# A change to a kernel

A Trainium2 kernel in raw Bass. Each change is traced through the code before it is run; then its result is given, and at the end why.

## The inputs

From the reference program:

~~~python
D_MODEL = 1024
BATCH = 1
SEQ = 512
DEPTH = 2
CHUNK = 64
N_META = 16
Q_BLOCK = 128
EPS = 1e-5
N_A_LAYERS = DEPTH // 2
N_B_LAYERS = DEPTH - N_A_LAYERS
DIFF_HEAD_DIM = 64
DIFF_HEADS = D_MODEL // (2 * DIFF_HEAD_DIM)
DIFF_V_DIM = 2 * DIFF_HEAD_DIM
ROPE_THETA = 500000.0
ROT_DIM = DIFF_HEAD_DIM // 4
MLA_HEADS = D_MODEL // 64
MLA_NOPE = 64
MLA_ROPE = 32
MLA_V = 64
Q_LORA = 3 * D_MODEL // 8
KV_LORA = D_MODEL // 4
MLA_ROPE_THETA = 10000.0
D_FF = 128 * ((8 * D_MODEL // 3 + 127) // 128)
CONV_W = 3
DEPTH_2 = 1
CONV_WIDTH = D_MODEL
CONV_K = 3
HEAD_DIM = 64
N_Q_HEADS = 8
N_KV_HEADS = 2
GQA_GROUP = N_Q_HEADS // N_KV_HEADS
WINDOW = 128
BLOCK = WINDOW
ROPE_THETA_2 = 10000.0
Q_WIDTH = N_Q_HEADS * HEAD_DIM
KV_WIDTH = N_KV_HEADS * HEAD_DIM
D_FF_2 = 2816
FFN_CONV_K = 3
IN_SIZES = (CONV_WIDTH, CONV_WIDTH, CONV_WIDTH, Q_WIDTH, KV_WIDTH, KV_WIDTH, D_MODEL, D_MODEL)
IN_WIDTH = sum(IN_SIZES)
IN_SPLITS = tuple(int(c) for c in np.cumsum(IN_SIZES)[:-1])
def setup_inputs(seed=0):
    out = dict(first_inputs(seed))
    for name, value in second_inputs(seed + 1).items():
        if name != "x":
            out[name + "_2"] = value
    return out
def setup_inputs(seed=0):
    import zlib
    import numpy as np
    out = dict(_drawn_inputs(seed))
    spreads = {}
    factors = {'kv_norm': 8.0,
     'kv_a_norm': 8.0,
     'b_attn_norm': 8.0,
     'b_q_a_norm': 8.0,
     'ffn_conv_b': 7.058,
     'norm_mix_w_2': 2.924,
     'b_attn_out_2': 44.136,
     'sinks_2': 43.346,
     'norm_ffn_w_2': 13.546,
     'ffn_conv_b_2': 18.775,
     'norm_final_w_2': 8.3,
     'b_in_2': 3.637}
    for name, (base, spread) in spreads.items():
        noise = np.random.default_rng([zlib.crc32(name.encode()), seed]).standard_normal(out[name].shape)
        drawn = base * np.exp(spread * noise) if base else spread * noise
        out[name] = __import__('jax').numpy.asarray(drawn.astype(out[name].dtype))
    for name, factor in factors.items():
        out[name] = (out[name] * factor).astype(out[name].dtype)
    return out
~~~

## The kernel

This version passes the check below. Parts that the changes do not touch are left out, as marked.

~~~python
from contextlib import ExitStack
import numpy as np
import concourse.bass as bass
from concourse import mybir
F32 = mybir.dt.float32
F32R = mybir.dt.float32r
I32 = mybir.dt.int32
ALU = mybir.AluOpType
ACT = mybir.ActivationFunctionType
AX = mybir.AxisListType
P = 128
D = 1024
KD = D // P
META = 16
SEQ = 512
T1 = META + SEQ
T2 = SEQ
T3 = SEQ + 4
CH = T1 // 2
# ... lines 20 to 24 left out
KKV = 2
KQ = 3
FF = 2816 // P
GROUPS = (8, 8, 6)
HB = 8
HW = HB * P
LO_CUTS = 4
# ... lines 32 to 39 left out
J_DD = J_F0 + FFN_HALVES
# ... lines 41 to 69 left out
N_A, N_SUB, N_F0, N_DD, N_KV, N_KQ, N_BO, N_FIN1, N_MIX, N_F2, N_FIN2 = 0, 1, 9, 10, 11, 12, 13, 14, 15, 16, 17
ACC = {N_F0: 1, N_DD: 10, N_KV: 19, N_KQ: 20, N_BO: 22, N_FIN1: 31, N_MIX: 40, N_F2: 49, N_FIN2: 58}
SQ = {N_A: 0, N_SUB: 8, N_F0: 16, N_DD: 24, N_KV: 32, N_KQ: 34, N_BO: 37, N_FIN1: 45, N_MIX: 53, N_F2: 61, N_FIN2: 69}
# ... lines 73 to 134 left out
def program(nc, x_t, stream, params, positions, out):
    tabs_dram = nc.inline_tensor(rotary_tables(), "rotary_tables").ap()
    consts_dram = nc.inline_tensor(shape_constants(), "shape_constants").ap()
    with ExitStack() as ctx:
        def sb(name, shape, dt=F32):
            return ctx.enter_context(nc.sbuf_tensor(name, shape, dt))
        def sem(name):
            return ctx.enter_context(nc.semaphore(name))
# ... lines 143 to 148 left out
        g_hi = sb("g_hi", [P, KD, T1], F32R)
        g_lo = sb("g_lo", [P, KD, T1], F32R)
        par = sb("par", [P, NPAR])
        cst = sb("cst", [P, 3 * P + 2])
        ones = sb("ones", [P, P])
        sum_hi, sum_lo = g_hi[:, KD - 1, :], g_lo[:, KD - 1, :]
        small = sb("small", [P, 128])
        acc = sb("acc", [P, T1])
        r = sb("r", [P, T1])
        sq = sb("sq", [P, 2, T1])
# ... lines 159 to 246 left out
        eps = small[:, 33:34]
# ... lines 248 to 260 left out
        ps = ctx.enter_context(nc.psum_tensor("ps", [P, 8, 512], F32))
# ... lines 262 to 270 left out
        lo_ready = sem("lo_ready")
        half_done = sem("half_done")
# ... lines 273 to 294 left out
        tile_taken = sem("tile_taken")
        sq_ready = sem("sq_ready")
        sum_hi_done = sem("sum_hi_done")
        sum_parts = sem("sum_parts")
        acc_step = sem("acc_step")
        ss_ready = sem("ss_ready")
        ln_done = sem("ln_done")
        r_ready = sem("r_ready")
# ... lines 303 to 305 left out
        g_ready = sem("g_ready")
# ... lines 307 to 352 left out
        o2_taken = sem("o2_taken")
        mix_step = sem("mix_step")
        mix_start = sem("mix_start")
        merge_step = sem("merge_step")
        gain_c_made = sem("gain_c_made")
        factor_step = sem("factor_step")
        h2_ready = sem("h2_ready")
        fin_ready = sem("fin_ready")
        fin_pool = sem("fin_pool")
# ... lines 362 to 367 stand in the diff
            return [(0, 0, T2)] if T == T2 else [(0, 0, T // 2), (1, T // 2, T // 2)]
        def result(j, T):
            b = 2 * (j % 2)
            return ps[:, b, 0:T2] if T == T2 else ps[:, b:b + 2, 0:T // 2]
        def cut(ap, T):
            return ap if T == T2 else ap.rearrange("p (c n) -> p c n", c=2)
        def tok(T):
            return slice(T1 - T, T1)
        def pcol(name, i=0):
            return par[:, PAR[name] + i:PAR[name] + i + 1]
        UNITS = 5
        def unit(idx):
            t = 4 - idx
            nq = P if t else META
            return t, nq, (META + P * (t - 1) if t else 0)
        def s_base(idx, m):
            return (2 + 2 * m) * 512 + 512 - (0 if idx else META)
# ... lines 385 to 388 left out
        def scores_b(idx):
            at_ = (3 * 512 - META, 2 * 512, 4 * 512, 4 * 512 + 272, 4 * 512 + 416)[idx]
            t, nq, _ = unit(idx)
            return flat[0:nq, at_:at_ + META + P * t]
# ... lines 393 to 404 left out
        def rows_b(h):
            return slice(64 * (h % 2), 64 * (h % 2) + 64)
        def rope_rows_b(h):
            return slice(0, ROPE) if h % 2 else slice(NOPE, QB)
        def piece_end(piece):
            if closes_half(piece):
                return half_done, J_P + half_of(piece) + 1
# ... lines 412 to 415 left out
        SPLITS = {N_F0: 0 + 1, N_BO: 0 + 2, N_F2: 0 + 3}
        block = ctx.enter_context(nc.Block())
        @block.sync
        def _(sp):
            def load_half(j, i=0):
                wait(sp, lo_ready, j - 3 + 4 * i)
                sp.dma_start(w_raw[:, j % 4, :], stream[j + 4 * i]).then_inc(raw_loaded[j % 4], 16)
            for j in range(4):
                sp.dma_start(h[:, 2 * j:2 * j + 2, :], x_t[:, 2 * j:2 * j + 2, :]).then_inc(x_loaded[j], 16)
                if j == 0:
                    load_half(0)
            for j in range(1, 4):
                load_half(j)
            with sp.Fori(0, HALVES // 4 - 1) as i:
                for j in range(4, 8):
# ... lines 431 to 441 stand in the diff
            def lo_part(j, i=0):
                pool.wait_ge(hi_ready, j + 1 + 4 * i)
                wait(pool, half_done, j - 3 + 4 * i)
                for c in range(0, HW, HW // LO_CUTS):
                    cols = slice(c, c + HW // LO_CUTS)
                    last = nc.gpsimd.tensor_tensor(w_lo[:, j % 4, cols], w_raw[:, j % 4, cols],
                                                   w_hi[:, j % 4, cols].bitcast(F32), ALU.subtract)
                last.then_inc(lo_ready, 1)
            nc.gpsimd.memset(v_meta[:, :, :], 0.0)
            nc.gpsimd.memset(pt_meta[:, :, :], 0.0)
            nc.gpsimd.memset(prob[:, :, :, :], 0.0).then_inc(blocks_clear, 1)
            for j in range(4):
                lo_part(j)
            with pool.Fori(0, HALVES // 4 - 1) as i:
                for j in range(4, 8):
                    lo_part(j, i)
# ... lines 458 to 467 stand in the diff
                s, c = j % 4, slice(b * P, (b + 1) * P)
                nc.tensor.matmul(out_ap, w_hi[:, s, c], xh[:, k, cols], start=first, stop=False)
                nc.tensor.matmul(out_ap, w_hi[:, s, c], xl[:, k, cols], start=False, stop=False)
                return nc.tensor.matmul(out_ap, w_lo[:, s, c], xh[:, k, cols], start=False, stop=last)
            def tile(j, tl, blocks, xh, xl, T, ready, i=0, first=0):
                pe.wait_ge(lo_ready, j + 1 + 4 * i)
                wait(pe, tile_taken, tl - 1 + 4 * i)
                for bank, t0, n in chunks(T):
                    for b in range(blocks):
                        if ready and not bank:
                            pe.wait_ge(ready[0], ready[1] + b + 1)
                        last = passes(ps[:, 2 * (j % 2) + bank, 0:n], j, b, xh, xl, b,
                                      slice(first + t0, first + t0 + n), b == 0, b == blocks - 1)
                last.then_inc(half_done, 1)
            def pair_blocks(j, tl, m, n, blocks, xh, xl, T, ready, b0=0, b1=KD):
                bank, t0, width = chunks(T)[n]
                if not n and not b0:
                    pe.wait_ge(lo_ready, j + m + 1)
                    wait(pe, tile_taken, tl + m - 1)
                for b in range(b0, min(b1, blocks - 1)):
                    if not m:
                        pe.wait_ge(ready[0], ready[1] + b + 1)
                    passes(ps[:, 2 * ((j + m) % 2) + bank, 0:width], j + m, b, xh, xl, b, slice(t0, t0 + width),
                           b == 0, False)
            def tile_pair(j, tl, blocks, xh, xl, T, ready, begun=False):
# ... lines 493 to 496 left out
                pe.wait_ge(ready[0], ready[1] + blocks)
                for m in range(2):
# ... lines 499 to 502 left out
                    last.then_inc(half_done, 1)
            def tiles(j, tl, n, blocks, xh, xl, T, ready, after_first=None, paired=False, begun=False, T_odd=None):
                done = 0
                def one(m, i=0):
                    Tm = T_odd if T_odd and m % 2 else T
                    tile(j + m, tl + m, blocks, xh, xl, Tm, ready, i, T - Tm)
                if paired:
                    tile_pair(j, tl, blocks, xh, xl, T, ready, begun)
                    done = 2
                if after_first:
                    one(0)
                    after_first()
                    done = 1
                turns = (n - done) // 4
                if turns > 1 and tl > 1:
                    with pe.Fori(0, turns) as i:
                        for m in range(4):
                            one(done + m, i)
                    done += 4 * turns
                for m in range(done, n):
                    one(m)
            def norm_sum(steps, T, src=acc, semaphore=acc_step, bank0=6, pieces=0):
                pe.wait_ge(semaphore, steps)
                for bank, t0, n in chunks(T):
                    wait(pe, chunk_taken, pieces + bank if not isinstance(pieces, int) or pieces else 0)
                    last = nc.tensor.matmul(ps[:, bank0 + bank, 0:n], ones[:, :], src[:, t0:t0 + n],
                                            start=True, stop=True)
                last.then_inc(ss_ready, 1)
            def sum_of_parts(n, T, bank0=6, pieces=0):
                pe.wait_ge(sum_parts, n)
                for bank, t0, width in chunks(T):
                    wait(pe, chunk_taken, pieces + bank if not isinstance(pieces, int) or pieces else 0)
                    out_ap = ps[:, bank0 + bank, 0:width]
                    nc.tensor.matmul(out_ap, ones[:, :].bitcast(F32R), sum_hi[:, t0:t0 + width], start=True, stop=False)
                    last = nc.tensor.matmul(out_ap, ones[:, :].bitcast(F32R), sum_lo[:, t0:t0 + width], start=False, stop=True)
                last.then_inc(ss_ready, 1)
            def ffn(j, tl, x0, g0, T, norm, Tn=None):
                Tn = Tn or T
                for n, g in enumerate(GROUPS):
# ... lines 542 to 549 stand in the diff
                    pe.wait_ge(tile_taken, TL_DD + m - 1)
                for bank, t0, n in chunks(T1):
                    for b in range(b0, b1):
                        if not m and not bank:
                            pe.wait_ge(x_ready, X_KV + b + 1)
                        last = passes(ps[:, 2 * ((J_DD + m) % 2) + bank, 0:n], J_DD + m, b, x_hi, x_lo, b,
                                      slice(t0, t0 + n), b == 0, b == KD - 1)
                if b1 == KD:
                    last.then_inc(half_done, 1)
            def attention_blocks(m, b0, b1):
                j = J_AO + m // 2
                if not b0:
                    pe.wait_ge(lo_ready, j + 1)
                    pe.wait_ge(tile_taken, TL_AO + m - 1)
                for b in range(b0, b1):
                    if not m and b < 3:
                        pe.wait_ge(x_ready, X_AO + b + 1)
                    last = passes(ps[:, 2 * ((J_AO + m) % 2), 0:T2], j, 4 * (m % 2) + b, x_hi, x_lo, b,
                                  slice(0, T2), b == 0, b == 3)
                if b1 == 4:
                    last.then_inc(half_done if m % 2 else first_of_two_done, 1)
            def key_rope_tile():
                bank0 = 2 * ((J_DD + 2) % 2)
                pe.wait_ge(krope_weights, 2)
                pe.wait_ge(tile_taken, TL_DD + 1)
# ... lines 575 to 579 left out
                last.then_inc(half_done, 1)
            def first_sum(k):
                pe.wait_ge(sq_ready, k + 1)
# ... lines 583 to 585 left out
                if k == KD - 1:
                    last.then_inc(ss_ready, 1)
            def piece_a(hd, p, summed=None):
# ... lines 589 to 594 left out
                if p == 0 and summed is not None:
                    pe.wait_ge(ln_done, N_SUB + summed + 1)
                for k in range(KD):
                    b = KD * m + k
                    if not c and (k == 0 or b % 6 == 0):
                        pe.wait_ge(lo_ready, J_A + 4 * hd + b // 6 + 1)
                    last = passes(ps[:, bank, 0:CH], J_A + b // 6, b % 6, x_hi, x_lo, k,
                                  slice(c * CH, c * CH + CH), k == 0, k == KD - 1)
                    if c and (b % 6 == 5):
                        last.then_inc(half_done, 1)
                if p < 5:
                    last.then_inc(chunk_done, 1)
            def first_key_pieces():
                for k in range(KD):
                    if k % 6 == 0:
                        pe.wait_ge(lo_ready, J_A + k // 6 + 1)
# ... lines 611 to 616 left out
                    if k == 5:
                        last.then_inc(half_done, 1)
# ... lines 619 to 668 left out
            def value_group(n):
                b, c = divmod(n, 2)
                t0, nt = (META + P * b, P) if b < 4 else (0, META)
                cols = slice(512 * c, 512 * c + 512)
                wait(pe, v_group_taken, n - 1)
                for k in range(KKV):
# ... lines 675 to 678 left out
                    if n == 9:
                        last.then_inc(half_done, 1 + k)
                if n < 9:
                    last.then_inc(v_group_done, 1)
            def piece_b(piece):
                kind, j = piece[0], J_P + half_of(piece)
                wait(pe, piece_taken, PIECES.index(piece))
                pe.wait_ge(lo_ready, j + 1)
# ... lines 687 to 711 left out
            def transposes_b(h, idx):
                t, pb, dst = 4 - idx, prob_b[idx], transposed_b(idx)
# ... lines 714 to 785 left out
            def last_head_a():
# ... lines 787 to 791 left out
                pe.wait_ge(ln_done, N_SUB + HEADS_A - 1)
# ... lines 793 to 804 left out
                pe.wait_ge(r_ready, N_SUB + HEADS_A - 1)
# ... lines 806 to 840 left out
            pe.wait_ge(lo_ready, J_B + KKV)
# ... lines 842 to 847 left out
            pe.wait_ge(tile_taken, TL_BO)
# ... lines 849 to 862 left out
            for m in range(TILES_C):
# ... lines 864 to 895 left out
                for u in range(8):
                    g, n = divmod(u, 4)
                    k0 = 0 if n else P
                    if m == unit2_at(u):
                        pe.wait_ge(k2q2_ready, 5)
                        wait(pe, masked, u)
                        for i in range(4):
                            e, pair = divmod(i, 2)
                            rows = slice(64 * e, 64 * e + 64)
                            last = nc.tensor.matmul(ps[:, 4 + e, pair * 256 + k0:pair * 256 + 256],
                                                    q2[rows, 2 * g + pair, n * P:n * P + P],
                                                    k2[rows, g, (n - 1) * P + k0:(n + 1) * P],
                                                    start=True, stop=True)
                        last.then_inc(s2_done, 1)
            tiles(J_CO, TL_CO, KD, KD, g_hi, g_lo, T2, (g_ready, G_CO), paired=True)
            attention_blocks(0, 0, 3), attention_blocks(1, 0, 2)
            pe.wait_ge(x_ready, X_AO + 4)
            attention_blocks(0, 3, 4), attention_blocks(1, 2, 4)
            for m in range(2, KD):
# ... lines 915 to 924 stand in the diff
            def square_sum(m, norm, T, i=0):
                dve.wait_ge(sq_ready, SQ[norm] + m + 1 + 4 * i)
                dve.wait_ge(acc_step, ACC[norm] + m + 1 + 4 * i)
                V.tensor_tensor(acc[:, 0:T], acc[:, 0:T], sq[:, m % 2, 0:T], ALU.add).then_inc(acc_step, 1)
            def clear_acc(norm):
                wait(dve, ss_ready, norm)
                V.memset(acc[:, :], 0.0).then_inc(acc_step, 1)
            def split_sum(n, norm, T):
                dve.wait_ge(acc_step, ACC[norm] + 9)
                V.tensor_copy(sum_hi[:, 0:T], acc[:, 0:T]).then_inc(sum_hi_done, 1)
                dve.wait_ge(sum_hi_done, n)
                V.tensor_tensor(sum_lo[:, 0:T], acc[:, 0:T], sum_hi[:, 0:T].bitcast(F32),
                                ALU.subtract).then_inc(sum_parts, 1)
            def scaled_operand(m, gain, x0, T, i=0):
                g = par[:, bass.ds(PAR[gain] + m + 4 * i, 1)] if not isinstance(i, int) else pcol(gain, m)
                operand(m, h[:, m + 4 * i, tok(T)], g, x0, T, i)
            def operand(m, hm, g, x0, T, i=0):
                V.tensor_scalar(x_hi[:, m + 4 * i, 0:T], hm, g, None, ALU.mult).then_inc(xh_done, 1)
                dve.wait_ge(xh_done, x0 + m + 1 + 4 * i)
                V.scalar_tensor_tensor(x_lo[:, m + 4 * i, 0:T], hm, g, x_hi[:, m + 4 * i, 0:T].bitcast(F32),
                                       ALU.mult, ALU.subtract).then_inc(x_ready, 1)
            def parts(src, hi, lo, done, count, ready):
                V.tensor_copy(hi, src).then_inc(done, 1)
                dve.wait_ge(done, count + 1)
                V.tensor_tensor(lo, src, hi.bitcast(F32), ALU.subtract).then_inc(ready, 1)
            def residual(j, tl, T, norm=None, gain=None, x0=0, Tn=None):
                Tn = Tn or T
# ... lines 952 to 963 stand in the diff
                        dve.wait_ge(half_done, j + m + 1 + 4 * i)
                        hm = cut(h[:, m + 4 * i, tok(T)], T)
                        V.tensor_tensor(hm, result(j + m, T), hm, ALU.add).then_inc(tile_taken, 1)
                        if norm is not None:
                            dve.wait_ge(tile_taken, tl + m + 1 + 4 * i)
                            if gain:
                                scaled_operand(m, gain, x0, T, i)
# ... lines 971 to 976 stand in the diff
                    o = PAR[f"conv{layer}"] + FF * k + f
                    return par[:, o:o + 1] if isinstance(i, int) else par[:, bass.ds(o + 2 * i, 1)]
                dve.wait_ge(half_done, j + 1 + 4 * i)
                V.tensor_tensor(cut(a_pad[:, 2:2 + T], T), result(j, T), cut(r[:, 0:T], T),
                                ALU.mult).then_inc(tile_taken, 1)
                dve.wait_ge(conv_start, pair + 1 + 2 * i)
                dve.wait_ge(tile_taken, tl + 1 + 4 * i)
                V.scalar_tensor_tensor(conv[:, 0:Tn], a_pad[:, c0 + 1:c0 + 1 + Tn], tap(1), conv[:, 0:Tn],
                                       ALU.mult, ALU.add).then_inc(conv_step, 1)
                dve.wait_ge(conv_step, 2 * pair + 1 + 4 * i)
                V.scalar_tensor_tensor(conv[:, 0:Tn], a_pad[:, c0 + 2:c0 + 2 + Tn], tap(2), conv[:, 0:Tn],
                                       ALU.mult, ALU.add).then_inc(conv_step, 1)
                dve.wait_ge(half_done, j + 2 + 4 * i)
                V.tensor_tensor(cut(b_val[:, 0:Tn], Tn), result(j + 1, Tn), cut(r[:, c0:T], Tn),
                                ALU.mult).then_inc(tile_taken, 1)
                dve.wait_ge(silu_ready, pair + 1 + 2 * i)
                dve.wait_ge(g_ready, g0 + 2 * i)
                dve.wait_ge(tile_taken, tl + 2 + 4 * i)
                V.tensor_tensor(hid[:, 0:Tn], silu[:, 0:Tn], b_val[:, 0:Tn], ALU.mult).then_inc(hid_step, 1)
                dve.wait_ge(hid_step, layer + 1 + pair + 1 + 2 * i)
                parts(hid[:, 0:Tn], g_hi[:, jj + 2 * i, 0:Tn], g_lo[:, jj + 2 * i, 0:Tn],
                      gh_done, g0 + 2 * i, g_ready)
            def last_residual1(j, tl, T):
                steps, squares = ACC[N_FIN1], SQ[N_FIN1]
                clear_acc(N_FIN1)
                V.memset(acc2, 0.0).then_inc(acc_step, 1)
                def square_sums(m):
                    for n, (total, part) in enumerate(((acc[:, 0:T2], sq[:, m % 2, 0:T2]), (acc2, sq2[:, m % 2, :]))):
                        dve.wait_ge(sq_ready, squares + 2 * m + n + 1)
                        dve.wait_ge(acc_step, steps + 2 + 2 * m + n)
                        V.tensor_tensor(total, total, part, ALU.add).then_inc(acc_step, 1)
                for m in range(KD):
                    dve.wait_ge(half_done, j + m + 1)
                    hm = cut(h[:, m, tok(T)], T)
                    V.tensor_tensor(hm, result(j + m, T), hm, ALU.add).then_inc(tile_taken, 1)
# ... lines 1012 to 1031 left out
            def first_residual1(j, tl, T):
                steps = angle_steps()
                dve.wait_ge(pos_loaded, 16)
                for m in range(KD):
                    dve.wait_ge(half_done, j + m + 1)
                    hm = cut(h[:, m, tok(T)], T)
                    V.tensor_tensor(hm, result(j + m, T), hm, ALU.add).then_inc(tile_taken, 1)
                    for n in range(3 * m, min(3 * m + 3, len(steps))):
                        wait(dve, ang_step, n)
                        steps[n]().then_inc(ang_step, 1)
            def ffn(j, tl, layer, g0, T, norm, norm_next, gain=None, x0=0, Tn=None):
                f, Tn = 0, Tn or T
                V.memset(a_pad[:, 0:2], 0.0).then_inc(hid_step, 1)
                dve.wait_ge(r_ready, norm + 1)
                for n, g in enumerate(GROUPS):
# ... lines 1047 to 1049 left out
                    j, tl, f, g0 = j + 2 * g, tl + 2 * g, f + g, g0 + g
# ... lines 1051 to 1063 left out
            def rotate(rows, cols, dst, steps):
                V.tensor_tensor(swapped[rows, cols], swapped[rows, cols], sin_r[rows, cols], ALU.mult).then_inc(rot_step, 1)
                dve.wait_ge(rot_step, steps + 1)
                V.tensor_tensor(dst, dst, swapped[rows, cols], ALU.add).then_inc(qk_ready, 1)
            def piece_a(hd, par_, p):
                m, c = divmod(p, 2)
                cols = slice(c * CH, c * CH + CH)
                if p < 5:
                    dve.wait_ge(chunk_done, 5 * hd + p + 1)
                else:
                    dve.wait_ge(half_done, J_A + 4 * hd + 4)
                src = ps[:, first_bank(hd, p), 0:CH]
                if m == 2:
                    V.tensor_tensor(vt_buf[:, cols], src, r[:, cols], ALU.mult).then_inc(chunk_taken, 1)
                    return
                dst = (k_buf, q_buf)[m]
                if not c:
                    wait(dve, qk_ready, 2 * hd + m)
                V.tensor_tensor(dst[:, par_, cols], src, cos_r[:, cols], ALU.mult).then_inc(rot_step, 1)
                V.stream_shuffle(swapped[:, cols], src, SWAP8).then_inc(chunk_taken, 1)
# ... lines 1084 to 1098 left out
            def combine(hd, turn, idx):
# ... lines 1100 to 1110 left out
                V.scalar_tensor_tensor(p0, p0, rec[:, 0:1], p1, ALU.mult, ALU.add).then_inc(a_ready, 1)
# ... lines 1112 to 1115 left out
            def maximum_b(h, idx):
# ... lines 1117 to 1119 left out
                if t:
                    V.memset(s[0:64, META + P * t - 64:], NEG).then_inc(corner_set_b, 1)
# ... lines 1122 to 1322 left out
            dve.wait_ge(acc_step, ACC[N_KQ] + 1)
            V.tensor_tensor(acc[:, :], acc[:, :], sq[:, 0, :], ALU.add).then_inc(acc_step, 1)
# ... lines 1325 to 1338 left out
            dve.wait_ge(r_ready, N_FIN1 + 1)
            dve.wait_ge(ss_ready, N_MIX + 1)
# ... lines 1341 to 1343 left out
            dve.wait_ge(r_ready, N_MIX + 1)
# ... lines 1345 to 1348 left out
            def rotate2(m):
# ... lines 1350 to 1358 left out
                if m:
                    V.tensor_tensor(y, y, swapped2, ALU.add).then_inc(k2q2_ready, 1)
# ... lines 1361 to 1366 left out
            def mix(jj, cx):
                w = PAR["conv_mix"] + jj
                if cx:
# ... lines 1370 to 1373 left out
                    for k in (1, 2):
                        V.scalar_tensor_tensor(mix_conv, mix_pad[:, k:k + T2], par[:, w + KD * k:w + KD * k + 1],
                                               mix_conv, ALU.mult, ALU.add).then_inc(mix_step, 1)
                        dve.wait_ge(mix_step, 4 * jj + 1 + k)
                else:
                    dve.wait_ge(y_ready, 9 + 3 * jj)
                    dve.wait_ge(g_ready, G_CO + jj)
# ... lines 1381 to 1383 left out
            def window_scores(u):
# ... lines 1385 to 1390 left out
                V.scalar_tensor_tensor(prob2[:, :, k0:], s, 0.125, mask, ALU.mult, ALU.add).then_inc(masked, 1)
# ... lines 1392 to 1399 left out
                V.tensor_tensor(sink_arg, sink, neg2, ALU.add).then_inc(max2_step, 1)
            def window_probs(u):
# ... lines 1402 to 1405 left out
                V.tensor_tensor(den2, sum2, sink_exp, ALU.add).then_inc(den_step, 1)
# ... lines 1407 to 1416 left out
            for m in range(TILES_C + 1):
# ... lines 1418 to 1422 left out
                if m < TILES_C:
                    dve.wait_ge(half_done, J_C + m + 1)
                    wait(dve, y_ready, m - 1)
                    V.tensor_tensor(y_val[:, m % 2, :], result(J_C + m, T2), r_c, ALU.mult).then_inc(tile_taken, 1)
# ... lines 1427 to 1429 left out
                if 2 <= m < 2 + KD:
                    hm = h[:, m - 2, META:T1]
# ... lines 1432 to 1438 left out
            dve.wait_ge(half_done, J_CO)
# ... lines 1440 to 1443 left out
            with dve.Fori(0, KD // 4) as i:
                for m in range(4):
                    dve.wait_ge(half_done, J_CO + m + 1 + 4 * i)
                    V.tensor_tensor(gates[:, m + 4 * i, :], result(J_CO + m, T2), gates[:, m + 4 * i, :],
                                    ALU.mult).then_inc(tile_taken, 1)
            dve.wait_ge(tile_taken, TL_AO)
            def merged_low(m):
                dve.wait_ge(gh_done, G_MX + m + 1)
                V.tensor_tensor(g_lo[:, m, 0:T2], merged[m % 2], g_hi[:, m, 0:T2].bitcast(F32),
                                ALU.subtract).then_inc(g_ready, 1)
            for m in range(KD):
                if m % 2:
                    dve.wait_ge(half_done, J_AO + m // 2 + 1)
                else:
                    dve.wait_ge(first_of_two_done, m // 2 + 1)
                V.scalar_tensor_tensor(y_val[:, m % 2, :], result(J_AO + m, T2), pcol("b_attn_out", m),
                                       gates[:, KD + m, :], ALU.add, ALU.mult).then_inc(tile_taken, 1)
                if m:
                    merged_low(m - 1)
                dve.wait_ge(tile_taken, TL_AO + m + 1)
                wait(dve, g_ready, G_MX + m - 1)
                V.tensor_tensor(merged[m % 2], y_val[:, m % 2, :], gates[:, m, :], ALU.add).then_inc(merge_step, 1)
            merged_low(KD - 1)
# ... lines 1467 to 1480 stand in the diff
            act.dma_start(par[:, :], params).then_inc(par_loaded, 16)
            act.dma_start(cst[:, :], consts_dram).then_inc(cst_loaded, 16)
            act.dma_start(cos_t, tabs_dram[0]).then_inc(tab_loaded, 16)
            act.dma_start(sin_t, tabs_dram[1]).then_inc(tab_loaded, 16)
            def log_exp_tables():
                A.preload_act_table_set("natural_log_exp_and_others")
            def hi_part(j, i=0, stride=4):
                if isinstance(j, int) and j >= HALVES:
                    return
                act.wait_ge(raw_loaded[j % 4], 16 * (j // 4 + 1) + 4 * stride * i)
                wait(act, half_done, j - 3 + stride * i)
                A.activation(w_hi[:, j % 4, :], w_raw[:, j % 4, :], ACT.Copy).then_inc(hi_ready, 1)
            def square(src, k, sq0, taken, steps, T, i=0):
# ... lines 1494 to 1500 stand in the diff
                else:
                    act.wait_ge(factor_step, 2)
# ... lines 1503 to 1510 stand in the diff
                        for m in range(4):
                            hi_part(j + m + 3, i)
                            if norm is not None:
# ... lines 1514 to 1525 stand in the diff
                    act.wait_ge(tile_taken, tl + m + 1)
                    A.activation(x_hi[:, m, 0:T2], h[:, m, META:T1], ACT.Copy, scale=gain_c[:, m:m + 1]
                                 ).then_inc(xh_done, 1)
                    act.wait_ge(acc_step, ACC[N_FIN1] + max(2 * m, 2))
                    hm = h[:, m, META:T1]
                    A.activation(sq[:, m % 2, 0:T2], hm, ACT.Square).then_inc(sq_ready, 1)
                    A.activation(sq2[:, m % 2, :], hm, ACT.Square, scale=pcol("final_norm", m)).then_inc(sq_ready, 1)
            def ffn(j, tl, layer, T, norm, norm_next, Tn=None):
                f, pair0, Tn = 0, FF * layer, Tn or T
                for n, g in enumerate(GROUPS):
                    if n == 0:
                        inverse_rms(norm, D, T, r)
                        act.wait_ge(hid_step, pair0 + layer + 1)
                    with act.Fori(0, g // 2) as i:
                        for q in range(2):
                            jq, pair = j + 2 * q, pair0 + f + q
                            hi_part(jq + 3, i)
                            o, b = PAR[f"conv{layer}"] + f + q, PAR[f"convb{layer}"] + f + q
                            act.wait_ge(tile_taken, tl + 2 * q + 1 + 4 * i)
                            A.activation(conv[:, 0:Tn], a_pad[:, T - Tn:T], ACT.Identity,
                                         bias=par[:, bass.ds(b + 2 * i, 1)],
                                         scale=par[:, bass.ds(o + 2 * i, 1)]).then_inc(conv_start, 1)
                            act.wait_ge(conv_step, 2 * pair + 2 + 4 * i)
                            act.wait_ge(hid_step, pair + layer + 1 + 2 * i)
                            A.activation(silu[:, 0:Tn], conv[:, 0:Tn], ACT.Silu).then_inc(silu_ready, 1)
                            hi_part(jq + 4, i)
                    j, tl, f = j + 2 * g, tl + 2 * g, f + g
                    if n == len(GROUPS) - 1:
                        log_exp_tables()
                    if layer == 1 and n == 1:
                        act.wait_ge(ang_step, 18)
                        A.activation(sin2, red, ACT.Sin).then_inc(tab2_made, 1)
                        A.activation(cos2, pos_f, ACT.Sin).then_inc(tab2_made, 1)
# ... lines 1559 to 1563 left out
            def exps(hd, turn, idx):
# ... lines 1565 to 1568 left out
                for m in range(2):
                    b, c = s_base(idx, m), slot + m
                    last = A.activation(prob_of(c)[0:nq, 0:nk], flat[0:nq, b:b + nk], ACT.Exp,
                                        bias=neg_max[0:nq, c:c + 1], accum_out=sums[0:nq, c:c + 1])
                last.then_inc(exp_done, 1)
            def take_transposed(hd, turn, idx):
# ... lines 1575 to 1581 left out
                A.activation(pt_meta[0:META, up, 0:nq], ps[0:META, bank, c:c + nq], ACT.Copy).then_inc(pt_ready, 1)
            def take_values(hd, par_):
                act.wait_ge(vt_done, hd + 1)
                A.activation(v_tok[:, par_, :], ps[:, 6, :], ACT.Copy)
                A.activation(v_meta[0:META, par_, :], ps[0:META, 7, 0:P], ACT.Copy).then_inc(v_ready, 1)
# ... lines 1587 to 1618 left out
            def take_group(n):
                b, c = divmod(n, 2)
                nt = P if b < 4 else META
                act.wait_ge(*((v_group_done, n + 1) if n < 9 else (half_done, J_P + 1)))
# ... lines 1623 to 1626 left out
            def take_piece(piece):
# ... lines 1628 to 1631 left out
                for h in (2 * p, 2 * p + 1):
                    last = A.activation(cut(buf[rows_b(h), h % 4, :], T1), ps[rows_b(h), 0:2, 0:CH], ACT.Copy,
                                        scale=96.0 ** -0.25)
# ... lines 1635 to 1647 left out
            def take_transposed_b(h, idx):
                act.wait_ge(t_done_b, 5 * h + idx + 1)
                wait(act, pv_done_b, 5 * (h - 1) + group_end(idx))
                A.activation(pt_b[idx], transposed_b(idx), ACT.Copy).then_inc(pt_ready_b, 1)
            def take_rest_b(h):
# ... lines 1653 to 1655 left out
                A.activation(pt_rest[:, 512:768], ps[:, 6, 0:256], ACT.Copy).then_inc(pt_ready_b, 3)
# ... lines 1657 to 1684 left out
            for m in range(KD):
                act.wait_ge(x_loaded[m // 2], 16)
                A.activation(o_buf[:, m, :], h[:, m, :], ACT.Square).then_inc(sq_ready, 1)
# ... lines 1688 to 1693 left out
            A.activation(lam_exp, lam_dot, ACT.Exp).then_inc(lam_exp_done, 1)
# ... lines 1695 to 1714 left out
            act.wait_ge(half_done, J_DD)
            act.wait_ge(tile_taken, TL_DD)
            for m in range(KD):
                A.activation(g_hi[:, m, :], h[:, m, :], ACT.Copy, scale=pcol("b_attn_norm", m)).then_inc(gh_done, 1)
            inverse_rms(N_DD, D, T1, r)
            for m, k in ((0, 0), (1, 1), (2, None), (3, 2), (4, 3), (5, 4)):
# ... lines 1721 to 1724 left out
                if k is not None:
                    norm = N_KV if k < KKV else N_KQ
# ... lines 1727 to 1741 left out
            A.activation(k_b[0:ROPE, 3, :], k_b[NOPE:QB, 0, :], ACT.Copy).then_inc(krope_placed, 1)
# ... lines 1743 to 1758 left out
            for m in range(TILES_C):
# ... lines 1760 to 1763 left out
                for u in range(8):
                    if m == unit2_at(u) + 3:
# ... lines 1766 to 1768 left out
                        A.activation(pt2[:, kb:, :], ps[:, 6 + kb:8, :], ACT.Copy).then_inc(pt2_ready, 1)
                    if m == unit2_at(u) + 1:
# ... lines 1771 to 1776 left out
                        A.activation(sink_exp, sink_arg, ACT.Exp).then_inc(sink_done, 1)
                if m == 4:
                    act.wait_ge(vt2_done, 1)
                    A.activation(v2, ps[:, 3, :].rearrange("p (b n) -> p b n", b=4), ACT.Copy).then_inc(v2_ready, 1)
                jj, part = divmod(m - 6, 3)
                if 0 <= jj < KD and part == 2:
                    act.wait_ge(mix_step, 4 * jj + 1)
                    act.wait_ge(pads_set, 1)
                    A.activation(mix_conv, mix_pad[:, 0:T2], ACT.Copy, scale=pcol("conv_mix", jj)
                                 ).then_inc(mix_start, 1)
                func = ACT.Identity
                if m == 0:
                    dst = cc_val
                elif m == 1:
                    dst = vt2
                elif m < 6:
                    dst = q2[:, m - 2, :]
                elif jj < KD:
                    dst = (cc_val, cx_val, cb_val)[part]
# ... lines 1796 to 1798 left out
                else:
                    dst, func = gates[:, m - 6 - 3 * KD, :], ACT.Sigmoid
                act.wait_ge(tile_taken, TL_C + m + 1)
                A.activation(dst, y_val[:, m % 2, :], func, bias=pcol("b_in", m)).then_inc(y_ready, 1)
            residual(J_CO, TL_CO, T2)
            for m in range(KD):
                if m % 2 == 0:
                    hi_part(J_AO + m // 2 + 3)
                act.wait_ge(merge_step, m + 1)
                A.activation(g_hi[:, m, 0:T2], merged[m % 2], ACT.Copy).then_inc(gh_done, 1)
# ... lines 1809 to 1816 stand in the diff
        out[:b.shape[0], n * P:n * P + b.shape[1]] = b
    return out
def column_tiles(w, cols=None):
    rows = w.shape[0] // P
    return [pack_half(*(w[k * P:(k + 1) * P, c:c + P] for k in range(rows)))
            for c in (range(0, w.shape[1], P) if cols is None else cols)]
def ffn_halves(w_in, w_out):
    halves, f0 = [], 0
    for g in GROUPS:
# ... lines 1826 to 1832 left out
def input_columns2():
    cb, cc, cx, q, k, v, gc, ga = 0, 1024, 2048, 3072, 3584, 3712, 3840, 4864
    perm = np.array(head_order2())
    cols = [np.concatenate([k + perm, k + 64 + perm])]
    cols.append(v + np.arange(P))
    cols += [np.concatenate([q + 64 * (2 * t) + perm, q + 64 * (2 * t + 1) + perm]) for t in range(4)]
    for t in range(KD):
        cols += [o + P * t + np.arange(P) for o in (cc, cx, cb)]
    cols += [o + P * t + np.arange(P) for o in (gc, ga) for t in range(KD)]
    return np.concatenate(cols)
def weight_stream(i):
    qkv = i["a_w_qkv"][0]
    halves = []
    for hd in range(HEADS_A):
        blocks = [qkv[k * P:(k + 1) * P, D * part + P * hd:D * part + P * hd + P]
# ... lines 1848 to 1886 left out
        "final_norm2": tiles_of(i["norm_final_w_2"]), "a_sub": tiles_of(i["a_sub_norm"][0]),
# ... lines 1888 to 1903 left out
def kernel(**inputs):
# ... lines 1905 to 1912 left out
    result = run_bass_kernel_spmd(nc, [arrays], core_ids=[0]).results[0]["out_t"]
    return np.ascontiguousarray(result.transpose(2, 1, 0).reshape(1, T2, D))
~~~

## The check

Each version is built for the chip and then run in the instruction-level simulator with its race detector on. The run must end, and the outputs must be finite and agree with the reference within bounds. A version can fail by a data race, a semaphore race, a deadlock, NaN or inf, wrong values, a read of memory that it has not written, or a refusal by the build. The simulator fills memory that was never written with NaN and refuses most reads of bytes that still belong to an earlier tile. The race detector takes semaphore waits and drains, with what follows from them, as order. Queue order serves between TensorE's matmuls and transposes, except in the row-tile case below; on another engine it does not order a compute instruction's write after an earlier compute instruction's read, whatever the distance. It also counts as data races, when nothing orders them, two engines on one PSUM bank and 32-partition quadrant, reads included; two matmuls from different row tiles of one tiling mode into one bank and quadrant; and two Pool instructions in which different Q7 cores both read or both write the same 16 partitions, the cores being counted from each operand's start partition. A wait on an engine's compute instruction covers its earlier compute instructions. Most reads of SBUF or PSUM bytes last written under another tensor's name are refused, padding included.

## Change 1, to the kernel above

~~~diff
--- before.py
+++ after.py
@@ -362,6 +362,17 @@
         gained = sem("gained")
         r_copied = sem("r_copied")
         stored = sem("stored")
+        part_done = sem("part_done")
+        part_taken = sem("part_taken")
+        WHOLE = KD // 2
+        HALF = T2 // 2
+        HALVES_OF_T = (slice(0, HALF), slice(HALF, T2))
+        def token_half(n):
+            return slice(META + n * HALF, META + (n + 1) * HALF)
+        def part_result(m, n):
+            if n:
+                return ps[:, (2 * (m % 2), 2 * (m % 2), 1, 3)[m - WHOLE], (0, 0, HALF, HALF)[m - WHOLE]:][:, 0:HALF]
+            return ps[:, (1, 3, 4, 5)[m - WHOLE], 0:HALF]
         def first_bank(hd, p):
             return p % 2 + (2 if isinstance(hd, int) and hd == 0 and p // 2 == 1 else 0)
         def chunks(T):
@@ -431,11 +442,20 @@
                     load_half(j, i)
             for j in range(HALVES // 4 * 4, HALVES):
                 load_half(j)
-            for m in (2, 3, 4, 0, 5, 1, 6, 7):
-                sp.wait_ge(fin_ready, m if m > 1 else 1)
-                if m < 2:
-                    sp.wait_ge(fin_pool, 2 + m)
-                sp.dma_start(out[:, m, :], h[:, m, META:T1]).then_inc(stored, 16)
+            def store(m, n):
+                sp.dma_start(out[:, m:m + 2, HALVES_OF_T[n]], h[:, m:m + 2, token_half(n)]).then_inc(stored, 16)
+            sp.wait_ge(fin_ready, 2)
+            store(2, 0)
+            sp.wait_ge(fin_pool, 2)
+            store(0, 0)
+            sp.wait_ge(fin_ready, 4)
+            store(4, 0)
+            sp.wait_ge(fin_ready, 6)
+            store(6, 0)
+            sp.wait_ge(fin_ready, 8)
+            store(2, 1)
+            sp.wait_ge(fin_ready, 12)
+            store(6, 1)
             sp.wait_ge(stored, 16 * KD)
         @block.gpsimd
         def _(pool):
@@ -458,10 +478,11 @@
             for j in range(HALVES // 4 * 4, HALVES):
                 lo_part(j)
             pool.wait_ge(gained, 2)
-            pool.wait_ge(r_copied, 1)
-            for m, c in ((0, 0), (0, 256), (1, 0)):
-                hm = h[:, m, META + c:META + c + 256]
-                nc.gpsimd.tensor_tensor(hm, hm, acc[:, c:c + 256], ALU.mult).then_inc(fin_pool, 1)
+            for n in range(2):
+                pool.wait_ge(r_copied, n + 1)
+                for m in range(2):
+                    hm = h[:, m, token_half(n)]
+                    nc.gpsimd.tensor_tensor(hm, hm, acc[:, HALVES_OF_T[n]], ALU.mult).then_inc(fin_pool, 1)
         @block.tensor
         def _(pe):
             def passes(out_ap, j, b, xh, xl, k, cols, first, last):
@@ -542,8 +563,32 @@
                     tiles(j, tl, 2 * g, KD, x_hi, x_lo, T, (x_ready, x0),
                           None if n else lambda: sum_of_parts(SPLITS[norm], T), T_odd=Tn)
                     j, tl = j + 2 * g, tl + 2 * g
-                    tiles(j, tl, KD, g, g_hi, g_lo, Tn, (g_ready, g0), paired=True)
+                    if norm == N_F2 and n == len(GROUPS) - 1:
+                        tiles(j, tl, WHOLE, g, g_hi, g_lo, Tn, (g_ready, g0), paired=True)
+                        last_tiles(j, tl, g)
+                    else:
+                        tiles(j, tl, KD, g, g_hi, g_lo, Tn, (g_ready, g0), paired=True)
                     j, tl, g0 = j + KD, tl + KD, g0 + g
+            def last_sum(n):
+                cols = HALVES_OF_T[n]
+                pe.wait_ge(acc_step, ACC[N_FIN2] + 8 + 3 * n)
+                nc.tensor.matmul(ps[:, 6, cols], ones[:, :], acc[:, cols], start=True, stop=False)
+                pe.wait_ge(sq_ready, SQ[N_FIN2] + KD + WHOLE * n)
+                nc.tensor.matmul(ps[:, 6, cols], ones[:, :], sq[:, 1, cols], start=False, stop=True).then_inc(ss_ready, 1)
+            def last_tiles(j, tl, blocks):
+                for n in range(2):
+                    for m in range(WHOLE, KD):
+                        if n == 0:
+                            pe.wait_ge(lo_ready, j + m + 1)
+                        elif m < WHOLE + 2:
+                            pe.wait_ge(tile_taken, tl + m - 1)
+                        for b in range(blocks):
+                            last = passes(part_result(m, n), j + m, b, g_hi, g_lo, b, HALVES_OF_T[n], b == 0,
+                                          b == blocks - 1)
+                        last.then_inc(part_done, 1)
+                        if n and m == WHOLE:
+                            last_sum(0)
+                last_sum(1)
             def latent_blocks(m, b0, b1):
                 if not b0:
                     pe.wait_ge(lo_ready, J_DD + m + 1)
@@ -915,10 +960,6 @@
                 attention_blocks(m, 0, 4)
             tiles(J_MX, TL_MX, KD, KD, g_hi, g_lo, T2, (g_ready, G_MX), paired=True)
             ffn(J_F2, TL_F2, X_F2, G_F2, T2, N_F2)
-            pe.wait_ge(acc_step, ACC[N_FIN2] + KD)
-            nc.tensor.matmul(ps[:, 6, 0:T2], ones[:, :], acc[:, 0:T2], start=True, stop=False)
-            pe.wait_ge(sq_ready, SQ[N_FIN2] + KD)
-            nc.tensor.matmul(ps[:, 6, 0:T2], ones[:, :], sq[:, 1, 0:T2], start=False, stop=True).then_inc(ss_ready, 1)
         @block.vector
         def _(dve):
             V = nc.vector
@@ -952,12 +993,7 @@
                 if norm is not None:
                     clear_acc(norm)
                 if norm == N_FIN2:
-                    for m in range(KD):
-                        dve.wait_ge(half_done, j + m + 1)
-                        V.tensor_tensor(h[:, m, META:T1], result(j + m, T), h[:, m, META:T1],
-                                        ALU.add).then_inc(tile_taken, 1)
-                        if m < KD - 1:
-                            square_sum(m, norm, Tn)
+                    last_residual2(j)
                     return
                 with dve.Fori(0, KD // 4) as i:
                     for m in range(4):
@@ -971,6 +1007,41 @@
                             square_sum(m, norm, Tn, i)
                 if norm in SPLITS:
                     split_sum(SPLITS[norm], norm, Tn)
+            def last_residual2(j):
+                steps, squares = ACC[N_FIN2], SQ[N_FIN2]
+                def part_square_sum(m, n):
+                    cols = HALVES_OF_T[n]
+                    dve.wait_ge(sq_ready, squares + m + 1 + WHOLE * n)
+                    dve.wait_ge(acc_step, steps + m + 1 + 3 * n)
+                    V.tensor_tensor(acc[:, cols], acc[:, cols], sq[:, m % 2, cols], ALU.add).then_inc(acc_step, 1)
+                def take_part(m, n):
+                    dve.wait_ge(part_done, m - WHOLE + 1 + WHOLE * n)
+                    hm = h[:, m, token_half(n)]
+                    V.tensor_tensor(hm, part_result(m, n), hm, ALU.add).then_inc(part_taken, 1)
+                def scale_part(m, n):
+                    dve.wait_ge(r_ready, N_FIN2 + 1 + n)
+                    hm = h[:, m, token_half(n)]
+                    V.scalar_tensor_tensor(hm, hm, pcol("final_norm2", m), ps[:, 7, HALVES_OF_T[n]], ALU.mult,
+                                           ALU.mult).then_inc(fin_ready, 1)
+                for m in range(WHOLE):
+                    dve.wait_ge(half_done, j + m + 1)
+                    V.tensor_tensor(h[:, m, META:T1], result(j + m, T2), h[:, m, META:T1], ALU.add).then_inc(tile_taken, 1)
+                    square_sum(m, N_FIN2, T2)
+                for m in range(WHOLE, KD):
+                    take_part(m, 0)
+                    if m < KD - 1:
+                        part_square_sum(m, 0)
+                take_part(WHOLE, 1)
+                part_square_sum(WHOLE, 1)
+                for m in range(WHOLE + 1, KD):
+                    scale_part(2 * (m - WHOLE), 0)
+                    take_part(m, 1)
+                    if m < KD - 1:
+                        part_square_sum(m, 1)
+                        scale_part(2 * (m - WHOLE) + 1, 0)
+                scale_part(KD - 1, 0)
+                for m in range(2, KD):
+                    scale_part(m, 1)
             def ffn_pair(j, tl, jj, f, layer, g0, T, Tn, i=0):
                 pair, c0 = FF * layer + f, T - Tn
                 def tap(k):
@@ -1467,14 +1538,6 @@
             dve.wait_ge(h2_ready, KD)
             residual(J_MX, TL_MX, T2, N_F2, "norm_ffn2", X_F2)
             ffn(J_F2, TL_F2, 2, G_F2, T2, N_F2, N_FIN2)
-            dve.wait_ge(r_ready, N_FIN2 + 1)
-            dve.wait_ge(gained, 2)
-            hm = h[:, 1, META + 256:T1]
-            V.tensor_tensor(hm, hm, ps[:, 7, 256:T2], ALU.mult).then_inc(fin_ready, 1)
-            for m in range(2, KD):
-                hm = h[:, m, META:T1]
-                V.scalar_tensor_tensor(hm, hm, pcol("final_norm2", m), ps[:, 7, 0:T2], ALU.mult,
-                                       ALU.mult).then_inc(fin_ready, 1)
         @block.scalar
         def _(act):
             A = nc.scalar
@@ -1494,7 +1557,7 @@
                 act.wait_ge(*taken)
                 wait(act, *steps)
                 A.activation(sq[:, k % 2, 0:T], src, ACT.Square).then_inc(sq_ready, 1)
-            def inverse_rms(norm, features, T, dst, bank0=6, mean=None, last=False):
+            def inverse_rms(norm, features, T, dst, bank0=6, mean=None):
                 if mean is None:
                     act.wait_ge(ss_ready, norm + 1)
                     src = ps[:, bank0, 0:T2] if T == T2 else ps[:, bank0:bank0 + 2, 0:T // 2]
@@ -1503,8 +1566,7 @@
                     src = mean
                 A.activation(cut(dst[:, 0:T], T), src, ACT.Ln, bias=eps, scale=1.0 / features).then_inc(ln_done, 1)
                 act.wait_ge(ln_done, norm + 1)
-                A.activation(ps[:, 7, 0:T] if last else dst[:, 0:T], dst[:, 0:T], ACT.Exp,
-                             scale=-0.5).then_inc(r_ready, 1)
+                A.activation(dst[:, 0:T], dst[:, 0:T], ACT.Exp, scale=-0.5).then_inc(r_ready, 1)
             def residual(j, tl, T, norm=None):
                 if j + KD + 3 <= HALVES:
                     with act.Fori(0, KD // 4) as i:
@@ -1514,12 +1576,31 @@
                                 square(h[:, m + 4 * i, tok(T)], m, SQ[norm], (tile_taken, tl + m + 1 + 4 * i),
                                        (acc_step, ACC[norm] + m + 4 * i), T)
                 else:
-                    for m in range(KD):
+                    for m in range(WHOLE):
                         hi_part(j + m + 3)
                         square(h[:, m, tok(T)], m, SQ[norm], (tile_taken, tl + m + 1), (acc_step, ACC[norm] + m), T)
                         if m < 2:
                             A.activation(h[:, m, META:T1], h[:, m, META:T1], ACT.Copy,
                                          scale=pcol("final_norm2", m)).then_inc(gained, 1)
+                    hi_part(j + KD - 1)
+                    for m in range(WHOLE, KD):
+                        part_square(m, 0)
+                    part_square(WHOLE, 1)
+                    last_rms(0)
+                    for m in range(WHOLE + 1, KD):
+                        part_square(m, 1)
+                    last_rms(1)
+            def part_square(m, n):
+                act.wait_ge(part_taken, m - WHOLE + 1 + WHOLE * n)
+                act.wait_ge(acc_step, ACC[N_FIN2] + m + (3 * n if m > WHOLE + 1 else 0))
+                A.activation(sq[:, m % 2, HALVES_OF_T[n]], h[:, m, token_half(n)], ACT.Square).then_inc(sq_ready, 1)
+            def last_rms(n):
+                cols = HALVES_OF_T[n]
+                act.wait_ge(ss_ready, N_FIN2 + 1 + n)
+                A.activation(r[:, cols], ps[:, 6, cols], ACT.Ln, bias=eps, scale=1.0 / D).then_inc(ln_done, 1)
+                act.wait_ge(ln_done, N_FIN2 + 1 + n)
+                A.activation(ps[:, 7, cols], r[:, cols], ACT.Exp, scale=-0.5).then_inc(r_ready, 1)
+                A.activation(acc[:, cols], r[:, cols], ACT.Exp, scale=-0.5).then_inc(r_copied, 1)
             def last_residual1(j, tl):
                 for m in range(KD):
                     hi_part(j + m + 3)
@@ -1809,8 +1890,9 @@
             log_exp_tables()
             residual(J_MX, TL_MX, T2, N_F2)
             ffn(J_F2, TL_F2, 2, T2, N_F2, N_FIN2)
-            inverse_rms(N_FIN2, D, T2, r, last=True)
-            A.activation(acc[:, 0:T2], r[:, 0:T2], ACT.Exp, scale=-0.5).then_inc(r_copied, 1)
+            for m, ready, count in ((4, fin_ready, 10), (0, fin_pool, 4)):
+                act.wait_ge(ready, count)
+                act.dma_start(out[:, m:m + 2, HALVES_OF_T[1]], h[:, m:m + 2, token_half(1)]).then_inc(stored, 16)
 def pack_half(*blocks):
     out = np.zeros((P, HW), np.float32)
     for n, b in enumerate(blocks):
~~~

### Trace

1. The hunks in order.
- Semaphores `part_done`, `part_taken`; WHOLE = 4, HALF = 256. `part_result(m, 0)` for m = 4..7 is banks 1, 3, 4, 5, columns 0:256. `part_result(m, 1)` is bank 0 (0:256), bank 2 (0:256), bank 1 (256:512), bank 3 (256:512).
- Sync: six stores of two `m` rows by one token half, gated by `fin_ready` and `fin_pool`.
- Pool: four products per half with `acc`, gated by `r_copied` n+1.
- PE `ffn`: the last group runs 4 whole tiles, then `last_tiles`; `last_sum(n)` writes bank 6, columns of half n.
- PE tail: the single sum into bank 6 is removed, with its `acc_step` and `sq_ready` waits.
- DVE: `last_residual2` replaces the N_FIN2 loop; the old scaling tail goes, with its `r_ready` and `gained` waits.
- ACT: `inverse_rms` loses `last`; `part_square` and `last_rms` are new, the latter reading bank 6 and writing bank 7, `r` and `acc`; two stores are issued from ACT.

2. Counts. A = ACC[N_FIN2] = 58, S = SQ[N_FIN2] = 69. `clear_acc` brings `acc_step` to 59, four `square_sum` calls to 63, `part_square_sum(4..6, 0)` to 66, and `(4..6, 1)` to 69. `last_sum(0)` waits for 58+8 = 66 and `last_sum(1)` for 69. Squares: whole tiles reach 73, `part_square(4..7, 0)` 77, `(4..7, 1)` 81. `last_sum` waits for 69+8 = 77 and 81. `part_square_sum(4, 1)` waits for `sq_ready` 78 and `acc_step` 66; `(6, 1)` for 80 and 68. Each number is the value its producer reaches.

3. `fin_ready` order: `scale_part` (2,0)=1, (3,0)=2, (4,0)=3, (5,0)=4, (6,0)=5, for m = 7 no odd part, then (7,0)=6, and (2..7,1) = 7..12. The stores wait for 2, 4, 6, 8, 10, 12, matching rows 2-3, 4-5, 6-7. `fin_pool` 2 and 4 cover rows 0-1. Eight stores of 16 give 128 = `16 * KD`. `scale_part` lacks the old `gained` wait, but it touches only rows 2..7, and Pool keeps `pool.wait_ge(gained, 2)`.

4. Can the queues deadlock? PE: `last_sum(0)` needs `acc_step` 66 and `sq_ready` 77, which need `part_done` 4, already issued. ACT `part_square(4, 1)` needs `part_taken` 5, from `take_part(4, 1)` at `part_done` 5, issued before `last_sum(0)`. DVE `scale_part(2, 0)` needs `r_ready` 18 from `last_rms(0)`, which needs `ss_ready` 18 only. PE (5,1) needs `tile_taken` tl+4, given early. ACT `part_square(7, 1)` needs `acc_step` 68, from `part_square_sum(5, 1)`, which needs square 79. `last_rms(1)` needs `last_sum(1)`. No cycle forms. `hi_part(j + KD - 1)` waits on `half_done` j+4, the last increment from the four whole tiles, and together with `hi_part(j+3..j+6)` it feeds `lo_ready` up to j+8.

5. Banks 0 to 5. With T == T2, `result` is bank 0 or 2. PE (4,1) writes bank 0 after `tile_taken` tl+3, the read of tile 2; (5,1) writes bank 2 after tl+4, the read of tile 3. This holds when j is even; the value of J_F2 is left out. PE (6,1) writes bank 1 and (7,1) bank 3 with no wait of their own, while DVE read those banks in `take_part(4, 0)` and `(5, 0)`. Both writes follow the wait `acc_step` 66 in `last_sum(0)`, which is `part_square_sum(6, 0)`, later on DVE than both reads, so that wait closes it. DVE reads each part after its `part_done` count, and the next PE writes go to other banks: (4,1) bank 0 while DVE reads bank 5, (6,1) bank 1 while DVE reads bank 2. The earlier users of banks 1, 3, 4, 5 lie far upstream, partly in lines left out.

6. Bank 6. ACT reads `ps[:, 6, 0:256]` in `last_rms(0)` after `ss_ready` 18. PE writes `ps[:, 6, 256:512]` in `last_sum(1)` after `acc_step` 69, from `part_square_sum(6, 1)`, which waited on `sq_ready` 80, an ACT instruction issued after `last_rms(0)`. A wait on an engine's compute instruction covers its earlier compute instructions, so the read precedes the write. The second `start=True` clears bits only; half 0 is already consumed.

7. Bank 7, half 0. ACT writes `A.activation(ps[:, 7, cols], r[:, cols], ACT.Exp, scale=-0.5)` and DVE reads it after `r_ready` 18. A DVE read of one PSUM input beside an SBUF tensor and a pointer scalar is legal.

8. Bank 7, half 1. Is the ACT write of `ps[:, 7, 256:512]` in `last_rms(1)` ordered after every DVE read of `ps[:, 7, 0:256]`? The Trainium skill's page "PSUM — Partial Sum Buffer" states that two engines on one bank and quadrant collide even at disjoint columns, and the check counts this as a race. DVE order in the last loop: m=5: scale(2,0), take(5,1), pss(5,1), scale(3,0); m=6: scale(4,0), take(6,1), pss(6,1), scale(5,0); m=7: scale(6,0), take(7,1); then `scale_part(KD - 1, 0)`. ACT's knowledge of DVE before the write: `part_taken` 8 in `part_square(7, 1)`, which is take(7,1); and `ss_ready` 19, from PE, which waited on `acc_step` 69 (pss(6,1)) and `sq_ready` 81. The latest DVE instruction covered is take(7,1). It covers the reads (2..6,0). `scale_part(7, 0)` is issued after take(7,1) and increments only `fin_ready`, to 6. ACT first waits on `fin_ready` (10) after `last_rms(1)`. In the other direction, `scale_part(7, 0)` waits only on `r_ready` 18, not 19. The DVE read of bank 7, all four quadrants, and the ACT write into bank 7 have no order between them.

9. `acc` as the copy of the factor. ACT writes `acc[:, 0:256]` after `ss_ready` 18, which follows PE's read and `acc_step` 66. DVE's later sums use columns 256:512 only. The write of `acc[:, 256:512]` follows `ss_ready` 19 and `acc_step` 69. Pool reads each half after `r_copied` n+1. Both are covered.

10. `sq` and `h`. `part_square(4, 1)` waits `acc_step` 62 only; it overwrites `sq[:, 0, 256:512]`, last read by `square_sum(2)` at 62. `(5,1)` waits 63, the read of `square_sum(3)`. `(6,1)` waits 67, pss(4,1); `(7,1)` waits 68, pss(5,1). `scale_part(m, n)` overwrites `h` that ACT squared; `r_ready` 18+n comes from ACT after those squares. DVE's take then scale on the same `h` half is ordered through `part_taken`, the square and `r_ready`. Each wait names the right reader.

11. Weighing. Counts, stores and deadlock close, as do banks 0 to 3 and 6 given an even j. The one fault is in step 8: `scale_part(7, 0)` reads bank 7 on DVE while `last_rms(1)` writes bank 7 on ACT, with no semaphore chain either way. The missing order is a property of the waits, so it stands on every schedule, although in time the read would usually finish first. The expected outcome is a data race reported as a PSUM bank conflict near the end of the run.

Verdict before the run: it fails with a data race (chance of passing: 10 in 100).

### Result

The version failed with a data race.

~~~text
PsumBankConflict: PSUM bank conflict (core 0): Activation WRITE(ps) and the earlier DVE READ(ps) both use PSUM bank 7, partitions 0-31, and nothing orders them: the earlier instruction is DVE instruction #1825 and engine Activation is only synchronized with DVE instructions through #1824.
Prior Instruction I-16708 : DVE TensorScalarPtr wait:S[r_ready]>=18 out=[dt.float32@h_set+3712:[[4224, 128], [1, 256]]] in=[dt.float32@h_set+3712:[[4224, 128], [1, 256]], dt.float32@par_set+71:[[684, 128], [1, 1]], dt.float32@ps_set+3584:[[4096, 128], [1, 256]]] op0=AluOpType.mult reverse0=False op1=AluOpType.mult reverse1=False apply_transpose=False is_tensor_scalar_addr=False is_scalar_tensor_tensor=True is_tensor_tensor_scan=False negate_second_output=False  update:S[fin_ready]++1
Current Instruction I-19732 : ACT Activation wait:S[ln_done]>=19 out=[dt.float32@ps_set+3840:[[4096, 128], [1, 256]]] in=[dt.float32@r_set+256:[[528, 128], [1, 256]], 0, -0.5, 0] func=ActivationFunctionType.Exp  update:S[r_ready]++1
~~~

## Trying a fix

Step 8 found it. DVE instruction #1825 is `scale_part(KD - 1, 0)`, with `r_ready` >= 18, reading bank 7 from ps_set+3584. The ACT `Exp` of `last_rms(1)`, with `ln_done` >= 19, writes ps_set+3840 in that bank, knowing DVE only through #1824, `take_part(7, 1)`.

~~~diff
--- before.py
+++ after.py
@@ -1600,4 +1600,6 @@
                 A.activation(r[:, cols], ps[:, 6, cols], ACT.Ln, bias=eps, scale=1.0 / D).then_inc(ln_done, 1)
                 act.wait_ge(ln_done, N_FIN2 + 1 + n)
+                if n:
+                    act.wait_ge(fin_ready, KD - 2)
                 A.activation(ps[:, 7, cols], r[:, cols], ACT.Exp, scale=-0.5).then_inc(r_ready, 1)
                 A.activation(acc[:, cols], r[:, cols], ACT.Exp, scale=-0.5).then_inc(r_copied, 1)
~~~

The sixth `fin_ready` increment is `scale_part(7, 0)`, so the second bank 7 write now follows all six half-0 reads. That instruction needs only `r_ready` 18, which ACT gave earlier, so no cycle forms. Increments 7 to 12 need `r_ready` 19 and come after the new wait. Bank 6, `acc` and `sq` keep their recounted orders. What remains is a fault this message hid, in the values or in left-out lines. Chance of passing: 88 in 100.

The patched version passed the check.

The pass confirms that `scale_part(7, 0)` before the second bank 7 write was the missing order; the patched version was not run on a chip. It cures the fault and keeps the change's halves. It gives up the overlap of that read with the second `Exp`, and holds the `acc` copy behind it too, which needed no such wait.

## Why change 1 failed

The rule is from the check and the Trainium skill, "PSUM — Partial Sum Buffer": two engines on one bank and quadrant collide even at disjoint columns. In the kernel before the change, the final factor was written into bank 7 once, and every DVE read of it followed `r_ready`.

On a chip, by the same page, an overlap of the two instructions raises `PSUM_COLLISION` and can give the reader wrong data; whether they overlap in time there is not run.

The trace in hindsight. Step 8 decided it. Step 1 miscounts Pool: the loop makes two products per half, four in all, not four per half. The later steps do not rest on that count, since step 3 uses `fin_pool` 2 and 4. Step 5 rested on left-out lines: the parity of J_F2 and the earlier users of banks 1, 3, 4, 5. Step 4's `hi_part` feed also assumed that the left-out HALVES is at least j + 8. The patched version leaves the PE code and those waits unchanged and passes, which settles these doubts for the check. Step 11's remark that the read "would usually finish first" is a timing guess, not run. The trace named no second fault, and the patched version's run showed none.

To carry over. When a PSUM result is split into column halves of one bank that are produced at different times, check that the second half's write is ordered against every read of the first half by another engine, including a read issued after the loop. Disjoint columns of one bank and quadrant give no protection.
